# A change to a kernel

A Trainium2 kernel in raw Bass. Each change is traced through the code before it is run; then its result is given, and at the end why.

## The inputs

From the reference program:

~~~python
D_MODEL = 1024
BATCH = 1
SEQ = 256
DEPTH = 1
N_MEM = 256
ATTN_HEADS = 8
ATTN_HEAD_DIM = D_MODEL // 16
DILATED_PATTERNS = ((128, 1), (512, 4), (2048, 16))
RET_HEADS = 4
RET_QK_DIM = D_MODEL // 16
RET_V_DIM = D_MODEL // 8
RET_CHUNK = 128
RET_BASE_EXP = 5
ATTN_WIDTH = ATTN_HEADS * ATTN_HEAD_DIM
RET_QK_WIDTH = RET_HEADS * RET_QK_DIM
RET_V_WIDTH = RET_HEADS * RET_V_DIM
MIX_WIDTH = ATTN_WIDTH + RET_V_WIDTH
IN_PROJ_COLS = 3 * ATTN_WIDTH + 2 * RET_QK_WIDTH + 2 * RET_V_WIDTH
MEM_HEADS = 4
MEM_HEAD_DIM = D_MODEL // MEM_HEADS
N_GROUPS = 4
EXPERTS_PER_GROUP = 8
N_EXPERTS = N_GROUPS * EXPERTS_PER_GROUP
EXPERT_TOP_K = 2
EXPERT_FF = D_MODEL // 2
MOE_BLOCK = 128
NORM_EPS = 1e-6
GN_EPS = 1e-5
NEG_INF = -1e30
DEPTH_2 = 2
HEAD_DIM = 64
BLK = 128
GRID_W = 64
WIN_HEADS = 4
WIN_KV_HEADS = 2
WINDOW = 128
MLA_HEADS = 4
MLA_Q_RANK = 256
MLA_KV_RANK = 128
MLA_NOPE = 64
MLA_ROPE = 32
MLA_V = 64
AX_HEADS = 4
AX_KV_HEADS = 2
DIFF_HEADS = 4
DIFF_QK = 32
def setup_inputs(seed=0):
    out = dict(first_inputs(seed))
    for name, value in second_inputs(seed + 1).items():
        if name != "x":
            out[name + "_2"] = value
    return out
def setup_inputs(seed=0):
    import zlib
    import numpy as np
    out = dict(_drawn_inputs(seed))
    spreads = {}
    factors = {'attn_q_norm_w': 2.729,
     'mem_q_norm_w': 3.449,
     'mem_k_norm_w': 3.367,
     'win_sink_2': 8.0,
     'mla_q_norm_2': 8.0,
     'mla_kv_norm_2': 8.0,
     'ax_q_norm_2': 8.0,
     'ax_k_norm_2': 8.0,
     'diff_subln_2': 8.0}
    for name, (base, spread) in spreads.items():
        noise = np.random.default_rng([zlib.crc32(name.encode()), seed]).standard_normal(out[name].shape)
        drawn = base * np.exp(spread * noise) if base else spread * noise
        out[name] = jnp.asarray(drawn.astype(out[name].dtype))
    for name, factor in factors.items():
        out[name] = (out[name] * factor).astype(out[name].dtype)
    return out
~~~

## The kernel

This version passes the check below. Parts that the changes do not touch are left out, as marked.

~~~python
from contextlib import ExitStack
import numpy as np
import concourse.bass as bass
from concourse import mybir
F32 = mybir.dt.float32
F32R = mybir.dt.float32r
I32 = mybir.dt.int32
ALU = mybir.AluOpType
ACT = mybir.ActivationFunctionType
X = mybir.AxisListType.X
P = 128
S = 256
NT = S // P
D = 1024
KD = D // P
CH = 2048
# ... lines 17 to 24 left out
NE, EG, NG = 32, 8, 4
# ... lines 26 to 30 left out
LAYERS = 2
DFF = 2816
FT = DFF // P
# ... lines 34 to 51 left out
class Steps:
    def __init__(self, eng, sem):
        self.eng, self.sem, self.n, self.base = eng, sem, 0, 0
    def then(self, ins):
        ins.then_inc(self.sem, 1)
        self.n += 1
        return ins
    def sync(self):
        self.eng.wait_ge(self.sem, self.base + self.n)
    def link(self, ins):
        self.then(ins)
        self.sync()
# ... lines 64 to 66 left out
def build(nc, d_x, d_mem, d_w1, d_we, d_wf, d_w2, d_cT1, d_row1, d_wr, d_cT2, d_row2, d_ln, d_tab, d_bias, d_out):
    ctx = ExitStack()
    with ctx:
# ... lines 70 to 82 left out
        bias = sb("bias", [P, 8, NT, S])
        ident = sb("ident", [P, P])
        before = sb("before", [P, P])
# ... lines 86 to 97 left out
        zeros = sb("zeros", [P, 512], mybir.dt.bfloat16)
        minus_half = sb("minus_half", [P, 8])
        grows = sb("grows", [P, P])
        gcol = sb("gcol", [P, 3 * LAYERS, 2, KD])
# ... lines 102 to 117 left out
        xTh2 = at("xTh2", work + 36864, [P, KD, S], F32R)
# ... lines 119 to 147 left out
        whd = [at("whd0", work + 8192, [P, D], F32R), at("whd1", work + 36864, [P, D], F32R)]
        wlu = [at("wlu0", work + 53248, [P, CH], F32R), at("wlu1", work + 45056, [P, CH], F32R)]
        wld = [at("wld0", work + 61440, [P, D], F32R), at("wld1", work + 40960, [P, D], F32R)]
        xh = at("xh", work + 12288, [P, KD, S], F32R)
        xl = at("xl", work + 20480, [P, KD, S], F32R)
        xf = at("xf", work + 20480, [P, KD, S])
        hh = [at(f"hh{i}", bias_at + i * 1024, [P, S], F32R) for i in range(2)]
        hl = [at(f"hl{i}", bias_at + 2048 + i * 1024, [P, S], F32R) for i in range(2)]
        sg = at("sg", bias_at + 4096, [P, 2, S])
        hf = at("hf", bias_at + 6144, [P, 2, S])
# ... lines 158 to 168 left out
        bank = [ctx.enter_context(nc.psum_tensor(f"bank{i}", [P, 512], F32)) for i in range(8)]
        def sem(name):
            return ctx.enter_context(nc.semaphore(name))
# ... lines 172 to 197 left out
        var_ok = sem("var_ok")
# ... lines 199 to 202 left out
        t_ps = sem("t_ps")
        t_out = sem("t_out")
# ... lines 205 to 241 left out
        xh_ok = sem("xh_ok")
        wh_ok = sem("wh_ok")
        wl_ok = sem("wl_ok")
        f_gu = sem("f_gu")
        f_sg = sem("f_sg")
        f_h = sem("f_h")
# ... lines 248 to 259 left out
        f_hv = sem("f_hv")
        rows_in = sem("rows_in")
        gcol_ps = sem("gcol_ps")
        gcol_ok = sem("gcol_ok")
        f_bk = sem("f_bk")
        w_bk = sem("w_bk")
        m_bk = sem("m_bk")
# ... lines 267 to 272 stand in the diff
        rs_sq, rsm = small[:, 2:4], small[:, 6:8]
        ssk = small[:, 236:244].rearrange("p (h t) -> p h t", t=NT)
        rsk = small[:, 244:252].rearrange("p (h t) -> p h t", t=NT)
        ssq = small[:, 8:40].rearrange("p (t h) -> p t h", t=NT)
        rsq = small[:, 40:72].rearrange("p (t h) -> p t h", t=NT)
        nmax = small[:, 72:76].rearrange("p (b t) -> p b t", b=2)
# ... lines 279 to 283 left out
        mean = small[:, 156:160].rearrange("p (t k) -> p t k", t=NT)
# ... lines 285 to 288 left out
        nmean, nmr = small[:, 232:233], small[:, 233:234]
        def tok(i):
            return slice(i * P, (i + 1) * P)
        class Unit:
            def __init__(self, q, k, v, scale, out, bias=None, sink=None, half=None):
                self.q, self.k, self.v, self.scale, self.out = q, k, v, scale, out
                self.bias, self.sink, self.half = bias, sink, half
                self.dv = v[0].shape[-1]
        def head_rows(T, blk, first, n):
            return [T[first:first + n, blk, tok(i)] for i in range(NT)], T[first:first + n, blk, :]
# ... lines 299 to 381 left out
        def high1_of(act, n):
# ... lines 383 to 385 left out
            act.activation(high1[n % 2], slot[n % SLOTS1], ACT.Copy).then_inc(dh_ok, 1)
# ... lines 387 to 394 left out
        def run2(l, r):
            chunks = [range(0, PART2[3]), range(PART2[4], DENSE2)][r]
            land = [dense_ready(l, c) for c in chunks]
            done = l * (DENSE2 - 1) + DENSE1 + r * PART2[3]
# ... lines 399 to 402 left out
        def act_high(act, run, c):
# ... lines 404 to 409 left out
            act.activation(run.highs[c % 2][:, 0:n], slot[run.slots[c]][:, 0:n], ACT.Copy).then_inc(dh_ok, 1)
        def low(eng, run, c, step=None):
            eng.wait_ge(dh_ok, run.high + (c + 1))
# ... lines 413 to 419 left out
        def act_high_T(act, run, weights=None):
            for j in range(4):
                act.wait_ge(t_ps, run.t + (j + 1))
                if weights is None:
                    ins = act.activation(xTh[:, 2 * j:2 * j + 2].rearrange("p k s -> p (k s)"), bank[4 + j][:], ACT.Copy)
                else:
                    for b in range(2):
                        k = 2 * j + b
                        ins = act.activation(xTh[:, k], bank[4 + j][:, b * S:(b + 1) * S], ACT.Copy,
                                             scale=weights[:, k:k + 1])
                ins.then_inc(th_ok, 1)
        def dve_low_T(dve, run, dst, weights=None):
            for j in range(4):
# ... lines 433 to 441 left out
                ins.then_inc(t_out, 1)
# ... lines 443 to 465 left out
        def pe_moe(pe, tokens):
            pe.wait_ge(t_out, 38)
# ... lines 468 to 566 left out
        def act_moe(act, st):
# ... lines 568 to 571 left out
            for j in (0, 2):
                act.wait_ge(t_ps, 34 + j + 1)
# ... lines 574 to 582 left out
            act.activation(gcol[:].rearrange("p j a k -> p (j a k)"), bank[7][:, 0:3 * LAYERS * 2 * KD], ACT.Copy).then_inc(gcol_ok, 1)
            def silu(it, e):
                act.wait_ge(e_used, it * 24 + LAST[e, "u"])
                act.activation(hact[:, e % 2], bank[4 + e % 2][:, 0:P], ACT.Silu).then_inc(m_sg, 1)
            def hidden_T(it, e):
                act.wait_ge(m_hp, it * 4 + (e + 1))
                act.activation(hTe[:, e % 2], bank[7][:, 0:P], ACT.Copy).then_inc(m_hT, 1)
            def out(it, e):
                out_rows(act, it, e, (0, 1), lambda o, i: act.activation(o, i, ACT.Copy), m_yA)
            def turn(it):
                act.wait_ge(m_st, it + 1)
                act.wait_ge(m_sc, it + 1)
                act.activation(sT[:], bank[7][:, 0:S], ACT.Copy).then_inc(m_sT, 1)
# ... lines 596 to 613 left out
        def dve_moe(dve, st):
            for j in (1, 3):
                dve.wait_ge(t_ps, 34 + j + 1)
                dve.tensor_tensor(xT[:, 2 * j:2 * j + 2, :], bank[T_MO[j]][:].rearrange("p (b s) -> p b s", b=2),
                                  bc(colw[:, 8, 2 * j:2 * j + 2], S), ALU.mult).then_inc(t_out, 2)
# ... lines 619 to 650 left out
            dve.tensor_reduce(ggate, gd, X, ALU.add).then_inc(r_ok, 1)
# ... lines 652 to 680 left out
            dve.tensor_scalar(last_turn[:], gs[:, 47:48], -1.0, None, ALU.add).then_inc(n_ok, 1)
            dve.tensor_scalar(last_pair_at[:], gs[:, 47:48], 0.5, -1.0, ALU.mult, ALU.add).then_inc(n_ok, 1)
# ... lines 683 to 723 left out
        FFN_W = 2 * FT
        POW2, VAR1, VAR2 = 8, 6, 8
# ... lines 726 to 732 left out
        def layer_loads(sp, last_pair):
            for p in range(2):
                sp.sem_inc(f_land[p], 16)
            for l in range(LAYERS):
                for f in range(2):
                    g = l * 2 + f
                    def tile(v, p):
                        sp.wait_ge(f_land[p], (g * (FT // 2) + v // 2 + 1) * 16)
                        sp.dma_start(ring[:, ring_tile(v):ring_tile(v) + FTW], d_wf[g * FT + v]).then_inc(f_land[p], 16)
                    for v in range(FSLOTS):
# ... lines 743 to 745 left out
                        elif f == 0:
                            sp.wait_ge(wl_ok, g * FFN_W + (2 * last_tile[(v + RING0) % FSLOTS] + 2))
# ... lines 748 to 750 left out
                    with sp.Fori(FSLOTS // 2, FT // 2) as i:
                        for p in range(2):
                            sp.wait_ge(wl_ok, i * 4 + (g * FFN_W + 2 * p + FFN_W + 2 - 2 * FSLOTS))
                            sp.wait_ge(f_land[p], (i + (g * (FT // 2) + 1)) * 16)
                            sp.dma_start(ring[:, bass.ds(ring_tile(i * 2 + p), FTW)],
                                         d_wf[i * 2 + (g * FT + p)]).then_inc(f_land[p], 16)
                    if f == 0:
                        for c in range(DENSE2):
                            s = dense_slot[c]
                            if c < SLOTS:
                                sp.wait_ge(wl_ok, g * FFN_W + (FFN_W + 2 * max(last_tile[q] for q in tiles_in(s)) + 2))
# ... lines 762 to 764 left out
        def ffn_high(act, g, t, p, down):
            dst, first = (whd[p], 2 * D) if down else (whu[p], 0)
            act.activation(dst[:], ring[:, bass.ds(ring_tile(t) + first, D if down else 2 * D)], ACT.Copy).then_inc(wh_ok, 1)
        def ffn_low(eng, t, p, down, done):
            src, dst, first = (whd[p], wld[p], 2 * D) if down else (whu[p], wlu[p], 0)
            eng.tensor_tensor(dst[:], ring[:, bass.ds(ring_tile(t) + first, D if down else 2 * D)], src[:].bitcast(F32),
                              ALU.subtract).then_inc(done, 1)
        def ffn_low_pieces(eng, t, p, done):
# ... lines 773 to 775 left out
            ins.then_inc(done, 1)
        def tile_landed(act, g, half, p):
            act.wait_ge(f_land[p], (half + (g * (FT // 2) + 2)) * 16)
# ... lines 779 to 784 left out
        def act_high_down(act, g):
            if g >= 1:
                act.wait_ge(f_dn, g * (FT + 1))
            ffn_high(act, g, 0, 0, True)
        def dve_first(dve, g):
            dve.wait_ge(wh_ok, g * FFN_W + 1)
            ffn_low(dve, 0, 0, False, wl_ok)
        def pool_second(pool, g):
            pool.wait_ge(wl_ok, (g + 1) * FFN_W + 1)
            pool.wait_ge(wh_ok, g * FFN_W + 2)
            ffn_low_pieces(pool, 1, 1, pre_ok)
        def pool_affine(pool, st, j, after):
            pool.wait_ge(*after)
            pool.wait_ge(t_ps, NORM_T[j] + 4)
            pool.wait_ge(ln_in, (j + 1) * 16)
            for i in range(NT):
                for c in range(2):
                    cols = slice(c * 512, (c + 1) * 512)
                    st.then(pool.tensor_tensor(x[:, i, cols], x[:, i, cols], ln[:, 0, cols], ALU.mult))
            st.sync()
            for i in range(NT):
                for c in range(2):
                    cols = slice(c * 512, (c + 1) * 512)
                    ins = pool.tensor_tensor(x[:, i, cols], x[:, i, cols], ln[:, 1, cols], ALU.add)
                    if i + c < 2:
                        st.then(ins)
# ... lines 811 to 816 stand in the diff
            ins.then_inc(f_dn, 1)
        def pe_norm_T(pe, j, tb, clear=False):
            pe_keep(pe, 7, 12)
            for i in range(NT):
                for b in range(KD):
                    if i == 0 and b == 0:
# ... lines 823 to 834 left out
                    if i == NT - 1 and b % 2 == 1:
                        ins.then_inc(t_ps, 1)
        def pe_ffn(pe, l, f):
# ... lines 838 to 844 left out
            xb = 4 * (g + (g + 1) // 2)
            def up(t, p):
                pe.wait_ge(wl_ok, t * 2 + (g * FFN_W + FFN_W + 1))
                for m in range(2):
                    for k in range(KD):
                        cols = slice(k * 2 * P + m * P, k * 2 * P + (m + 1) * P)
                        for n, (w, v) in enumerate(((whu, xh), (whu, xl), (wlu, xh))):
                            ins = pe.matmul(bank[4 + p][:, m * S:(m + 1) * S], w[p][:, cols], v[:, k],
                                            start=(k == 0 and n == 0), stop=(k == KD - 1 and n == 2))
                ins.then_inc(f_gu, 1)
            def up_first():
                pe.wait_ge(wl_ok, g * FFN_W + FFN_W + 1)
                if g == 0:
                    pe.wait_ge(t_out, tb + 1)
# ... lines 859 to 872 stand in the diff
            def down_into(t, p, b, done=None):
                for v, w in ((hh, whd), (hl, whd), (hh, wld)):
                    ins = pe.matmul(bank[b][:], v[p][:, tok(b // 2)], w[p][:, b % 2 * 512:(b % 2 + 1) * 512],
                                    start=False, stop=False, skip_group_check=True)
                if done is not None:
                    ins.then_inc(done, 1)
                return ins
            def down_ready(t):
                pe.wait_ge(f_h, t + (g * FT + 1))
                pe.wait_ge(wl_ok, t * 2 + (g * FFN_W + FFN_W + 2))
            def down(t, p):
                down_ready(t)
                for i in range(NT):
                    for v, w in ((hh, whd), (hl, whd), (hh, wld)):
                        for c in range(2):
                            ins = pe.matmul(bank[2 * i + c][:], v[p][:, tok(i)], w[p][:, c * 512:(c + 1) * 512],
# ... lines 889 to 904 stand in the diff
        def act_ffn(act, st, l, f):
            g = l * 2 + f
            tb = l * T2 + (T1 + (0 if f == 0 else T2 - 4))
            if g == 0:
                act_second(act, 0)
                for j in range(4):
                    act.wait_ge(t_ps, tb + (j + 1))
                    act.activation(xh[:, 2 * j:2 * j + 2].rearrange("p k s -> p (k s)"), bank[4 + j][:], ACT.Copy)\
                       .then_inc(xh_ok, 1)
                act_high_down(act, 0)
            else:
# ... lines 916 to 931 stand in the diff
            load_ln(act, j)
            if f == 0:
                act_high(act, run2(l, 0), 0)
            silu(FT - 2, 0)
            down_free(FT - 2)
            ffn_high(act, g, FT - 1, 1, True)
            if f == 1 and l < LAYERS - 1:
                act_first(act, g + 1)
            silu(FT - 1, 1)
# ... lines 941 to 944 left out
        def dve_ffn(dve, st, l, f):
            g = l * 2 + f
            tb = l * T2 + (T1 + (0 if f == 0 else T2 - 4))
            if g == 0:
                for j in range(4):
                    dve.wait_ge(t_ps, tb + (j + 1))
                    dve.wait_ge(xh_ok, j + 1)
                    dve.tensor_tensor(xl[:, 2 * j:2 * j + 2].rearrange("p k s -> p (k s)"), bank[4 + j][:],
# ... lines 953 to 959 stand in the diff
            dve.memset(small[:, 234:235], 0.0).then_inc(wl_ok, 1)
            def low(t, p, down):
                dve.wait_ge(wh_ok, t * 2 + (g * FFN_W + (2 if down else 1)))
# ... lines 963 to 978 stand in the diff
                dve_first(dve, g + 1)
            hidden(FT - 1, 1)
        def load_ln(act, j):
            act.dma_start(ln[:].rearrange("p a d -> p (a d)"), d_ln[j]).then_inc(ln_in, 16)
        def norm_sums(dve, st, j, scale, waits, between=None):
            st.sync()
            if j > 0:
                dve.wait_ge(xp_ok, j)
            for b in range(4):
                i, c = b // 2, b % 2
                part = x[:, i, c * 512:(c + 1) * 512]
                dve.wait_ge(*waits[b])
                st.link(dve.scalar_tensor_tensor(part, part, ALPHA / scale, bank[b][:], ALU.mult, ALU.add))
                st.then(dve.bn_stats(bn[:, i, c], part))
# ... lines 993 to 1001 stand in the diff
            return POW1 + j // 3 * POW2 + (1, 5, 7)[j % 3]
        def layer_norm(dve, st, j, scale, waits):
            norm_sums(dve, st, j, scale, waits)
            dve.wait_ge(pow_ok, norm_pow(j) + 1)
            for c in range(2):
                part = x[:, 1, c * 512:(c + 1) * 512]
# ... lines 1008 to 1040 stand in the diff
        def last_norm(dve, st, j, scale, waits):
            norm_sums(dve, st, j, scale, waits)
            dve.wait_ge(ln_in, (j + 1) * 16)
            for i in range(NT):
                st.then(dve.scalar_tensor_tensor(x[:, i], x[:, i], mean[:, i, 0:1], ln[:, 0], ALU.subtract, ALU.mult))
            st.sync()
            for i in range(NT):
                dve.wait_ge(pow_ok, norm_pow(j) + i)
                dve.scalar_tensor_tensor(x[:, i], x[:, i], rs[:, i:i + 1], ln[:, 1], ALU.mult, ALU.add)\
# ... lines 1050 to 1054 left out
        def pe_layers(pe, tokens):
            for l in range(LAYERS):
# ... lines 1057 to 1059 left out
                for n in range(3):
# ... lines 1061 to 1063 left out
                    pe_part(pe, run2(l, 0), n, xTh2, xl, n, *((tb, None, l * 12 + 5) if n == 0 else ()))
                pe.wait_ge(den_a, l * 3 + (DENA1 + 2))
                pe.wait_ge(den_v, l * 3 + (DENV1 + 2))
                def group(n, b):
# ... lines 1068 to 1070 left out
                    ins.then_inc(t_ps, 1)
                def latents(blocks, b):
# ... lines 1073 to 1076 left out
                    ins.then_inc(t_ps, 1)
# ... lines 1078 to 1090 left out
                def between(u):
# ... lines 1092 to 1095 left out
                    if u == 1:
                        pe.wait_ge(t_out, tb + 7)
                        latents((2,), 6)
                    if u == 2:
                        pe.wait_ge(d_land[s], landed)
                        pe.wait_ge(t_out, tb + 9)
# ... lines 1102 to 1119 left out
                    if 9 <= u < 13:
                        j = u - 9
                        pe.wait_ge(t_out, tb + 10 + j)
# ... lines 1123 to 1126 left out
                        ins.then_inc(t_ps, 1)
                def before_scores(u):
                    if u in QK_READY:
                        pe.wait_ge(t_out, tb + QK_READY[u])
                pe.wait_ge(ta_out, l + 1)
                pe.wait_ge(t_out, tb + 6)
# ... lines 1133 to 1142 left out
        def act_layers(act, st):
            for l in range(LAYERS):
# ... lines 1145 to 1160 left out
                act.dma_start(bias[:].rearrange("p h t s -> p (h t s)"), d_bias[1]).then_inc(bias_in, 16)
# ... lines 1162 to 1165 left out
                act.wait_ge(t_ps, tb + 5)
                act.activation(qkT2[:, 0:2].rearrange("p k s -> p (k s)"), bank[4][:], ACT.Copy).then_inc(ta_out, 1)
# ... lines 1168 to 1170 left out
                def between(u):
                    if u in (2, 3):
                        i = u - 2
                        act.wait_ge(mla_ps, l * 3 + i + 1)
                        act.activation(qm[:, i].rearrange("p h d -> p (h d)"), bank[7 - i][:, 0:BH * BQ], ACT.Copy)\
                           .then_inc(c_a, 1)
                act_units(act, units2, lg2, l * UNITS2 + UNITS1, old=1, between=between)
                act.wait_ge(dh_ok, run.high + 1)
# ... lines 1179 to 1188 left out
                act_norm(act, st, l * 3 + 1)
                act_ffn(act, st, l, 1)
        def dve_layers(dve, st):
            for l in range(LAYERS):
                dve_ffn(dve, st, l, 0)
                tb = l * T2 + (T1 + 4)
# ... lines 1195 to 1201 stand in the diff
                st.link(dve.tensor_tensor(prod, lp[:, :, 0], lp[:, :, 1], ALU.mult))
                dve.tensor_reduce(lam2, prod, X, ALU.add).then_inc(lam_in, 1)
                def squares():
                    dve.wait_ge(den_a, l * 3 + (DENA1 + 1))
                    dve.wait_ge(den_v, l * 3 + (DENV1 + 1))
                    for i in range(NT):
                        lat, ax = tmp2[:, 0:384], tmp2[:, 384:768]
                        st.then(dve.tensor_tensor(lat, proj2[:, i, CQ:CQ + 384], proj2[:, i, CQ:CQ + 384], ALU.mult))
                        st.link(dve.tensor_tensor(ax, proj2[:, i, C0:C0 + 384], proj2[:, i, C0:C0 + 384], ALU.mult))
                        st.then(dve.tensor_reduce(ssq[:, i, 0:1], lat[:, 0:QW], X, ALU.add))
                        st.then(dve.tensor_reduce(ssq[:, i, 1:2], lat[:, QW:384], X, ALU.add))
                        st.link(dve.tensor_reduce(ssq[:, i, 2:8], ax.rearrange("p (h d) -> p h d", h=6), X, ALU.add))
                    for a, b, width in ((0, 1, QW), (1, 2, KVW), (2, 8, 64)):
                        ins = dve.tensor_scalar(rsq[:, :, a:b], ssq[:, :, a:b], 1.0 / width, EPS2, ALU.mult, ALU.add)
                        if a < 2:
                            st.then(ins)
                    ins.then_inc(var_ok, 1)
                def scales():
                    dve.wait_ge(pow_ok, l * POW2 + (POW1 + 3))
                    for i in range(NT):
                        st.then(dve.tensor_scalar(proj2[:, i, CQ:CQ + QW], proj2[:, i, CQ:CQ + QW], rsq[:, i, 0:1], None, ALU.mult))
                        ins = dve.tensor_scalar(proj2[:, i, CQ + QW:CQ + 384], proj2[:, i, CQ + QW:CQ + 384],
                                                rsq[:, i, 1:2], None, ALU.mult)
                        if i < NT - 1:
                            st.then(ins)
                    st.sync()
                    ins.then_inc(t_src, 1)
                    for i in range(NT):
                        ax = proj2[:, i, C0:C0 + 384].rearrange("p (h d) -> p h d", h=6)
                        st.then(dve.tensor_tensor(ax, ax, bc(rsq[:, i, 2:8], 64), ALU.mult))
                    st.sync()
                    for i in range(NT):
                        ins = dve.tensor_tensor(proj2[:, i, C0:C0 + 384], proj2[:, i, C0:C0 + 384], row2[:, 0:384], ALU.mult)
                        if i < NT - 1:
                            st.link(ins)
                    ins.then_inc(ax_ok, 1)
                def project(c):
# ... lines 1239 to 1245 stand in the diff
                                                          proj2[:, 1, n * D:n * D + width], width)
                        for n, width in enumerate((D, D, W3))])
                def group(n, b, inc=1, scale=1.0):
                    dve.wait_ge(t_ps, tb + (n + 5 if n < 3 else n + 7))
                    dve.tensor_scalar(qkT2[:, 2 * n:2 * n + 2].rearrange("p k s -> p (k s)"), bank[b][:], scale, None,
                                      ALU.mult).then_inc(t_out, inc)
                def latents(first, n, b, at_t):
                    dve.wait_ge(t_ps, at_t)
                    dve.tensor_tensor(cT[:, first:first + n], bank[b][:, 0:n * S].rearrange("p (b s) -> p b s", b=n),
                                      bc(colw2[:, KD + first:KD + first + n], S), ALU.mult).then_inc(t_out, 1)
                def keys_values(i, b):
                    dve.wait_ge(*((mla_ps, l * 3 + 3), (d_used, used + PART2[4]))[i])
                    kv = bank[b][:].rearrange("p (h d) -> p h d", h=BH)
                    st.then(dve.tensor_copy(km[:, i, :, 0:64], kv[:, :, 0:64]))
# ... lines 1260 to 1262 left out
                def between(u):
# ... lines 1264 to 1279 left out
                    if 9 <= u < 13:
                        j = u - 9
                        dve.wait_ge(t_ps, tb + (12 + j))
                        at_b = 10 + 4 * (j % 2) + 2 * (j // 2)
                        dve.tensor_scalar(qkT2[0:BQ, at_b:at_b + 2, :],
                                          bank[7 - j % 2][0:BQ].rearrange("p (b s) -> p b s", b=2),
                                          (BQ ** -0.5, 1.0)[j % 2], None, ALU.mult).then_inc(t_out, 1)
                    if u == DIFF_DONE + 1:
# ... lines 1288 to 1291 left out
                        dve.tensor_scalar(rsq[:, :, 0:4], ssq[:, :, 0:4], 1.0 / 64, EPS2, ALU.mult, ALU.add).then_inc(var_ok, 1)
# ... lines 1293 to 1310 left out
                waits = [(f_bk, l * 6 + 3 + b + 1) for b in range(3)] + [(f_dn, (l * 2 + 2) * (FT + 1))]
                (layer_norm if l < LAYERS - 1 else last_norm)(dve, st, l * 3 + 2, 0.5, waits)
        def pool_layers(pool, st):
# ... lines 1314 to 1326 left out
            for l in range(LAYERS):
# ... lines 1328 to 1335 left out
                for i in range(NT):
                    pool.wait_ge(var_ok, l * VAR2 + (VAR1 + 1 + i))
                    inverse_root(pool, rs[:, i:i + 1])
                pool_affine(pool, st, l * 3, (t_out, tb + 4))
                pool.wait_ge(var_ok, l * VAR2 + (VAR1 + 3))
# ... lines 1341 to 1365 left out
                pool.wait_ge(var_ok, l * VAR2 + (VAR1 + 4))
# ... lines 1367 to 1369 left out
                pool.wait_ge(t_ps, tb + 15)
# ... lines 1371 to 1380 left out
                for i in range(NT):
                    pool.wait_ge(var_ok, l * VAR2 + (VAR1 + 5 + i))
# ... lines 1383 to 1386 left out
                for i in range(NT):
                    pool.wait_ge(var_ok, l * VAR2 + (VAR1 + 7 + i))
                    inverse_root(pool, rs[:, i:i + 1])
        @block.sync
        def _(sp):
# ... lines 1392 to 1420 left out
            for dst, src in loads:
                sp.dma_start(dst[:] if not isinstance(dst, bass.AP) else dst, src).then_inc(consts_in, 16)
# ... lines 1423 to 1425 left out
            for n in range(3, DENSE1):
                dense_chunk(n)
                if n == 7:
                    sp.dma_start(bias[:], d_bias[0]).then_inc(bias_in, 16)
# ... lines 1430 to 1435 left out
            for free in (12, 13, 0, 1, 2, 3, 10, 11, 14, 15, 4, 16, 17, 5, 6, 8, 7, 9, 18, 19, 20):
# ... lines 1437 to 1446 left out
                elif free < ESLOTS + 2:
                    sp.wait_ge(t_ps, 34)
# ... lines 1449 to 1460 left out
            with sp.Fori(0, last_pair) as prev:
# ... lines 1462 to 1469 left out
        def pe_T(pe, srcs, base, rows=P):
            for j in range(0, len(srcs), 2):
                n = j // 2
                if n >= 4:
                    pe.wait_ge(t_out, base + (n - 3))
# ... lines 1475 to 1477 left out
                ins.then_inc(t_ps, 1)
        def pe_tiles_T(pe, src, base, wait0, wait1, keep=16):
            pe_keep(pe, 7, keep)
            for i, (ready, value) in enumerate((wait0, wait1)):
                pe.wait_ge(ready, value)
                for b in range(KD):
                    ins = pe.transpose(bank[4 + b // 2][:, (b % 2) * S + i * P:(b % 2) * S + (i + 1) * P],
                                       src[:, i, b * P:(b + 1) * P], ident[:])
                    if i == NT - 1 and b % 2 == 1:
                        ins.then_inc(t_ps, 1)
        def pe_part(pe, run, part, xh, xl, n, tb=None, banks=None, tops=None):
            sel = 4 * (n % 2)
            end, width = run.parts[part]
            first = run.parts[part - 1][0] if part else 0
            halves = range(0, width, 512)
# ... lines 1493 to 1499 stand in the diff
                    pe.wait_ge(dlp_ok, run.low_p + (c + 1))
                else:
                    pe.wait_ge(dlv_ok, run.low_v + (c - 1))
                per = KD // (end - first)
                wh, wl = (w[:, 0:per * width].rearrange("p (k n) -> p k n", k=per)
                          for w in (run.highs[c % 2], slot_r[run.slots[c]]))
                def products(kk, i, columns, passes=range(3)):
                    k = (c - first) * per + kk
                    for m in passes:
                        v, w = ((xh, wh), (xh, wl), (xl, wh))[m]
                        for c0 in columns:
                            c1 = min(c0 + 512, width)
                            ins = pe.matmul(bank[sel + 2 * i + c0 // 512][:, 0:c1 - c0], v[:, k, tok(i)],
                                            w[:, kk, c0:c1], start=(k == 0 and m == 0),
                                            stop=(k == KD - 1 and m == 2))
                    return ins
                if split:
                    for passes in ((0, 1), (2,)):
# ... lines 1518 to 1523 stand in the diff
                    for kk in range(per):
                        for i in range(NT):
                            ins = products(kk, i, halves)
                else:
                    for i in range(NT):
                        for c0 in halves:
                            for kk in range(per):
                                ins = products(kk, i, [c0])
# ... lines 1532 to 1534 left out
                            elif i == 0:
# ... lines 1536 to 1543 left out
        def pe_dense1(pe, n0, banks, xl, chunks=range(4), tb=None, staggered=True):
            for c in chunks:
                n = n0 + c
                if tb is not None:
                    pe.wait_ge(t_out, tb + c + 1)
                pe.wait_ge(*low_at(n))
                wh, wl = (w.rearrange("p (k n) -> p k n", k=2) for w in (high1[n % 2], slot_r[n % SLOTS1]))
                def products(kk, i, columns):
                    k = 2 * c + kk
                    for m, (v, w) in enumerate(((xTh, wh), (xTh, wl), (xl, wh))):
                        for h in columns:
                            ins = pe.matmul(bank[banks[2 * i + h]][:], v[:, k, tok(i)], w[:, kk, h * 512:(h + 1) * 512],
# ... lines 1556 to 1581 left out
        def pe_rows_T(pe, src, banks, waits):
            for i in range(NT):
                for b in range(KD):
# ... lines 1585 to 1588 left out
                    if i == NT - 1 and b % 2 == 1:
                        ins.then_inc(t_ps, 1)
        def pe_pair_T(pe, srcs, b):
# ... lines 1592 to 1594 left out
            ins.then_inc(t_ps, 1)
        def act_high_pair(act, t, b, dst, j, weights):
            act.wait_ge(t_ps, t)
            for h in range(2):
                k = 2 * j + h
                ins = act.activation(dst[:, k], bank[b][:, h * S:(h + 1) * S], ACT.Copy,
                                     scale=1.0 if weights is None else weights[:, k:k + 1])
            ins.then_inc(th_ok, 1)
        def dve_low_pair(dve, th, b, high, dst, j, weights):
# ... lines 1604 to 1609 left out
            ins.then_inc(t_out, 1)
        def act_memory(act, n, h, b, key):
            act.wait_ge(d_used, n + 1)
            act.wait_ge(pow_ok, 2)
            if not key:
                act.wait_ge(t_ps, 27 + h)
# ... lines 1616 to 1629 left out
        def dve_key_T(dve, h):
            dve.wait_ge(t_ps, 27 + h)
            dve.tensor_tensor(mkT[:, 2 * h:2 * h + 2, :], bank[KEY_T[h]][:].rearrange("p (b s) -> p b s", b=2),
                              bc(colw[:, 2, 2 * h:2 * h + 2], S), ALU.mult).then_inc(t_out, 1)
# ... lines 1634 to 1650 left out
        def dve_T(dve, dst, nblocks, base, weights=None, rows=P):
            for j in range(0, nblocks, 2):
                b = min(2, nblocks - j)
                dve.wait_ge(t_ps, base + (j // 2 + 1))
# ... lines 1655 to 1659 left out
                ins.then_inc(t_out, 1)
# ... lines 1661 to 1713 left out
        def act_units(act, units, lg, n0, old=0, between=None):
            for u, unit in enumerate(units):
# ... lines 1716 to 1721 left out
                for i in range(NT):
                    if unit.bias is None:
                        src, dst, scale = bank[b][:, i * S:(i + 1) * S], lg[:, b, i, 0:S], unit.scale
                    else:
                        w = S + (unit.sink is not None)
                        src = dst = lg[:, b, i, 0:w]
                        scale = 1.0
# ... lines 1729 to 1734 left out
                act.activation(pT_at[:, b].rearrange("p t s -> p (t s)"), bank[2 + b][:], ACT.Copy).then_inc(pt_ok, 1)
# ... lines 1736 to 1770 left out
        def dve_units(dve, st, units, lg, n0, old=0, between=None):
# ... lines 1772 to 1805 left out
        def _(pool):
# ... lines 1807 to 1811 left out
            def heads(k, n, width):
                pool.wait_ge(var_ok, k)
# ... lines 1814 to 1823 left out
            for h in range(RH):
                pool.wait_ge(var_ok, 2 + h)
# ... lines 1826 to 1841 left out
        def _(pe):
# ... lines 1843 to 1849 left out
            pe.wait_ge(t_out, 4)
            pe_rows_T(pe, memt, T_IN, [(mem_in, 16)] * 4)
            pe_dense1(pe, IN1, BANKS_IN[0], xTl0, range(2, 4), staggered=False)
            pe.wait_ge(t_out, 8)
# ... lines 1854 to 1864 left out
            for j in range(4, 6):
                pe.wait_ge(t_out, 8 + j - 3)
# ... lines 1867 to 1870 left out
            pe.wait_ge(t_out, 14)
# ... lines 1872 to 1907 left out
            def scores(u):
                pe.wait_ge(ex_ok, AH + u - 1)
                pe.wait_ge(t_out, (27, 28, 29, 30)[u])
# ... lines 1911 to 1913 left out
            def probs_T(u):
                pe.wait_ge(pt_ok, AH + u - 1)
                if u == 0:
                    pe.wait_ge(t_out, 29)
                pe_probs_T(pe, u, AH + u, lg1, 0)
            def values(u):
                pe.wait_ge(o_ok, AH + u - 1)
                pe.wait_ge(mu_ok, MH + u + 1)
                if u == 1:
                    pe.wait_ge(t_out, 30)
                pe_values(pe, u, AH + u, units1[AH + u], 0)
            def memory_values(h):
                if h < 2:
                    pe.wait_ge(t_out, 28)
# ... lines 1928 to 1968 left out
        def _(act):
# ... lines 1970 to 2013 left out
            act.activation(proj[:, :, 2560:3072], proj[:, :, 2560:3072], ACT.Silu).then_inc(gate_ok, 1)
# ... lines 2015 to 2044 left out
            for h in range(2):
                act.wait_ge(*((w_bk, 3), (half_ok, 5))[h])
                act.activation(mq[:, 0, h * 512:(h + 1) * 512], bank[BANKS_MQ[h]][:], ACT.Copy).then_inc(mq_bk, 1)
# ... lines 2048 to 2055 left out
            def exponentials(u):
# ... lines 2057 to 2060 left out
                for i in range(NT):
                    ins = act.activation(lg1[:, b, i, 0:S], bank[b][:, i * S:(i + 1) * S], ACT.Exp, bias=nmax[:, b, i:i + 1],
                                         scale=rsq[:, i, u:u + 1], accum_out=den[:, b, i:i + 1])
                ins.then_inc(ex_ok, 1)
            def probs(u):
# ... lines 2066 to 2068 left out
                act.activation(pT_at[:, b].rearrange("p t s -> p (t s)"), bank[2 + b][:], ACT.Copy).then_inc(pt_ok, 1)
# ... lines 2070 to 2083 left out
        def _(dve):
            st = Steps(dve, dve_step)
            dve.sem_inc(wl_ok, 2 * FT)
            dve.memset(zeros[:], 0.0).then_inc(z_ok, 1)
# ... lines 2088 to 2099 left out
            def qk_T(j):
                dve.wait_ge(t_ps, 9 + j)
                dve.tensor_tensor(qkT[:, 2 * j:2 * j + 2, :], bank[T_IN[j % 4]][:].rearrange("p (b s) -> p b s", b=2),
                                  bc(colw[:, 3:5].rearrange("p a b -> p (a b)")[:, 2 * j:2 * j + 2], S), ALU.mult).then_inc(t_out, 1)
# ... lines 2104 to 2119 left out
            qk_squares(1).then_inc(var_ok, 1)
# ... lines 2121 to 2143 left out
            dve.tensor_scalar(lt[:, 2], lt[:, 1], 1.0, None, ALU.add).then_inc(lgam, 1)
# ... lines 2145 to 2148 left out
            def exponents(h):
# ... lines 2150 to 2152 left out
                dve.scalar_tensor_tensor(dec[:, h % 2], rel[:, 1], lgm[:, RH + h:RH + h + 1], dec[:, h % 2],
                                         ALU.mult, ALU.add).then_inc(rd_in, 1)
# ... lines 2155 to 2159 left out
            def ret_out(h):
# ... lines 2161 to 2168 left out
                ins.then_inc(var_ok, 1)
# ... lines 2170 to 2219 left out
            def mq_T(j):
                dve.wait_ge(t_ps, 23 + j)
                dve.tensor_tensor(mqT[:, 2 * j:2 * j + 2, :], bank[T_MQ[j]][:].rearrange("p (b s) -> p b s", b=2),
                                  bc(colw[:, 7, 2 * j:2 * j + 2], S), ALU.mult).then_inc(t_out, 1)
# ... lines 2224 to 2235 left out
            ins.then_inc(var_ok, 1)
# ... lines 2237 to 2276 left out
def lay_out(a):
# ... lines 2278 to 2292 left out
    up = a["w_exp_up"][0].reshape(NE, 4, 2, P, 4, P)
    gu = np.stack([gate, up], 5).transpose(0, 1, 3, 2, 4, 5, 6).reshape(NE, 4, P, CH)
    down = a["w_exp_down"][0].reshape(NE, 2, 2, P, D).transpose(0, 1, 3, 2, 4).reshape(NE, 2, P, CH)
# ... lines 2296 to 2302 left out
    cols = np.concatenate([ob + np.arange(416), oc + q64, oc + np.arange(256, 512),
# ... lines 2304 to 2371 left out
~~~

## The check

Each version is built for the chip and then run in the instruction-level simulator with its race detector on. The run must end, and the outputs must be finite and agree with the reference within bounds. A version can fail by a data race, a semaphore race, a deadlock, NaN or inf, wrong values, a read of memory that it has not written, or a refusal by the build. The simulator fills memory that was never written with NaN and refuses most reads of bytes that still belong to an earlier tile.

## Change 1, to the kernel above

~~~diff
--- before.py
+++ after.py
@@ -267,6 +267,7 @@
         xc_ok = sem("xc_ok")
         xf_ok = sem("xf_ok")
         xp_ok = sem("xp_ok")
+        xk_ok = sem("xk_ok")
         pre_ok = sem("pre_ok")
         z_ok = sem("z_ok")
         ss, rs = small[:, 0:2], small[:, 4:6]
@@ -811,6 +812,8 @@
             st.sync()
             ins.then_inc(xp_ok, 1)
         NORM_T = [l * T2 + T1 + t for l in range(LAYERS) for t in (4, T2 - 4, T2)]
+        def gate_bank(t, p):
+            return bank[3 if isinstance(t, int) and t == 0 else 4 + p]
         def clear_sums(pe):
             for b in range(4):
                 ins = pe.matmul(bank[b][:], zeros[:, 0:P], zeros[:], start=True, stop=False, skip_group_check=True)
@@ -859,14 +862,15 @@
                 for low_x in (False, True):
                     for m in range(2):
                         for k in range(KD):
-                            if m == 0 and k % 2 == 0:
-                                if low_x:
-                                    pe.wait_ge(t_out, tb + (k // 2 + 1))
-                                else:
-                                    pe.wait_ge(xh_ok, xb + (k // 2 + 1))
+                            if m == 0 and low_x and k % 2 == 0:
+                                pe.wait_ge(t_out, tb + (k // 2 + 1))
+                            elif m == 0 and not low_x and k == 0 and g > 0:
+                                pe.wait_ge(xk_ok, l * 3 + (0 if f == 0 else 2))
+                            elif m == 0 and not low_x and (k == 1 or k % 2 == 0):
+                                pe.wait_ge(xh_ok, xb + (k // 2 + 1))
                             cols = slice(k * 2 * P + m * P, k * 2 * P + (m + 1) * P)
                             for w, v in (((whu, xl),) if low_x else ((whu, xh), (wlu, xh))):
-                                ins = pe.matmul(bank[4][:, m * S:(m + 1) * S], w[0][:, cols], v[:, k],
+                                ins = pe.matmul(gate_bank(0, 0)[:, m * S:(m + 1) * S], w[0][:, cols], v[:, k],
                                                 start=(not low_x and m == 0 and k == 0 and w is whu), stop=False,
                                                 skip_group_check=True)
                 ins.then_inc(f_gu, 1)
@@ -889,16 +893,29 @@
                                             start=False, stop=False, skip_group_check=True)
                 ins.then_inc(f_dn, 1)
             up_first()
-            with pe.Fori(0, FT // 2 - 1) as i:
+            up(1, 1)
+            down_ready(0)
+            pe.matmul(bank[3][:], zeros[:, 0:P], zeros[:], start=True, stop=False, skip_group_check=True)
+            down(0, 0)
+            up(2, 0)
+            down(1, 1)
+            with pe.Fori(1, FT // 2 - 1) as i:
                 for p in range(2):
                     up(i * 2 + (p + 1), 1 - p)
                     down(i * 2 + p, p)
             up(FT - 1, 1)
             down_ready(FT - 2)
-            for b in range(3):
-                down_into(FT - 2, 0, b)
-            down_ready(FT - 1)
-            for b in range(3):
+            down_into(FT - 2, 0, 0)
+            down_into(FT - 2, 0, 1)
+            pe.wait_ge(wl_ok, (FT - 1) * 2 + (g * FFN_W + FFN_W + 2))
+            pe.wait_ge(f_hv, (FT - 1) * 2 + (g * FT * 2 + 2))
+            for w in (whd, wld):
+                pe.matmul(bank[0][:], hh[1][:, tok(0)], w[1][:, 0:512], start=False, stop=False, skip_group_check=True)
+            pe.wait_ge(f_h, FT - 1 + (g * FT + 1))
+            pe.matmul(bank[0][:], hl[1][:, tok(0)], whd[1][:, 0:512], start=False, stop=False, skip_group_check=True)\
+              .then_inc(f_bk, 1)
+            down_into(FT - 2, 0, 2)
+            for b in (1, 2):
                 down_into(FT - 1, 1, b, f_bk)
             down_into(FT - 2, 0, 3, f_dn)
             down_into(FT - 1, 1, 3, f_dn)
@@ -916,16 +933,19 @@
                 act_norm_T(act, l * 3 + (f - 1 if f == 0 else 1), tb)
             def silu(t, p):
                 act.wait_ge(f_gu, t + (g * FT + 1))
-                act.activation(sg[:, p], bank[4 + p][:, 0:S], ACT.Silu).then_inc(f_sg, 1)
+                act.activation(sg[:, p], gate_bank(t, p)[:, 0:S], ACT.Silu).then_inc(f_sg, 1)
             def down_free(t):
                 act.wait_ge(f_dn, t + (g * (FT + 1) + 1))
-            with act.Fori(0, FT // 2 - 1) as i:
+            def tiles(i):
                 for p in range(2):
                     silu(i * 2 + p, p)
                     down_free(i * 2 + p)
                     ffn_high(act, g, i * 2 + (p + 1), 1 - p, True)
                     tile_landed(act, g, i + 1, p)
                     ffn_high(act, g, i * 2 + (p + 2), p, False)
+            tiles(0)
+            with act.Fori(1, FT // 2 - 1) as i:
+                tiles(i)
             j = l * 3 + 2 * f
             if j > 0:
                 act.wait_ge(xp_ok, j)
@@ -953,7 +973,7 @@
                                       xh[:, 2 * j:2 * j + 2].rearrange("p k s -> p (k s)").bitcast(F32),
                                       ALU.subtract).then_inc(t_out, 1)
             else:
-                dve_norm_T(dve, l * 3 + (f - 1 if f == 0 else 1), xh)
+                dve_norm_T(dve, l * 3 + (f - 1 if f == 0 else 1), xh, tb)
             dve.wait_ge(wh_ok, g * FFN_W + 3)
             ffn_low(dve, 0, 0, True, wl_ok)
             dve.wait_ge(pre_ok, g + 1)
@@ -963,16 +983,19 @@
                 ffn_low(dve, t, p, down, wl_ok)
             def hidden(t, p):
                 dve.wait_ge(f_sg, t + (g * FT + 1))
-                dve.tensor_tensor(hf[:, p], sg[:, p], bank[4 + p][:, S:2 * S], ALU.mult).then_inc(f_hv, 1)
+                dve.tensor_tensor(hf[:, p], sg[:, p], gate_bank(t, p)[:, S:2 * S], ALU.mult).then_inc(f_hv, 1)
                 dve.wait_ge(f_hv, t * 2 + (g * FT * 2 + 1))
                 dve.tensor_copy(hh[p][:], hf[:, p]).then_inc(f_hv, 1)
                 dve.wait_ge(f_hv, t * 2 + (g * FT * 2 + 2))
                 dve.tensor_tensor(hl[p][:], hf[:, p], hh[p][:].bitcast(F32), ALU.subtract).then_inc(f_h, 1)
-            with dve.Fori(0, FT // 2 - 1) as i:
+            def tiles(i):
                 for p in range(2):
                     hidden(i * 2 + p, p)
                     low(i * 2 + (p + 1), 1 - p, True)
                     low(i * 2 + (p + 2), p, False)
+            tiles(0)
+            with dve.Fori(1, FT // 2 - 1) as i:
+                tiles(i)
             hidden(FT - 2, 0)
             low(FT - 1, 1, True)
             if f == 1 and l < LAYERS - 1:
@@ -993,9 +1016,6 @@
                 if c == 1:
                     st.sync()
                     st.link(dve.bn_aggr(mean[:, i], bn[:, i].rearrange("p c k -> p (c k)")))
-                    if i == 0:
-                        st.then(dve.tensor_scalar(nmean, mean[:, 0, 0:1], -1.0, None, ALU.mult))
-                        st.sync()
                     dve.tensor_scalar(rs[:, i:i + 1], mean[:, i, 1:2], 1.0, EPS2 / scale ** 2, ALU.mult, ALU.add)\
                        .then_inc(var_ok, 1)
         def norm_pow(j):
@@ -1008,33 +1028,47 @@
                 dve.tensor_scalar(part, part, mean[:, 1, 0:1], rs[:, 1:2], ALU.subtract, ALU.mult)\
                    .then_inc((xc_ok, x_ok)[c], 1)
         def act_norm(act, st, j):
+            act.wait_ge(var_ok, j // 3 * VAR2 + VAR1 + (1, 5, 7)[j % 3])
+            st.link(act.activation(nmean, mean[:, 0, 0:1], ACT.Copy, scale=-1.0))
             act.wait_ge(pow_ok, norm_pow(j))
             st.link(act.activation(nmr, nmean, ACT.Copy, scale=rs[:, 0:1]))
             act.activation(x[:, 0], x[:, 0], ACT.Identity, bias=nmr, scale=rs[:, 0:1]).then_inc(x0_ok, 1)
         def act_norm_T(act, j, tb):
             act.wait_ge(gcol_ok, 1)
-            for k in range(KD):
-                if k % 2 == 0:
-                    act.wait_ge(t_ps, tb + (k // 2 + 1))
-                ins = act.activation(xf[:, k], bank[4 + k // 2][:, (k % 2) * S:(k % 2 + 1) * S], ACT.Identity,
-                                     bias=gcol[:, j, 1, k:k + 1], scale=gcol[:, j, 0, k:k + 1])
-                if k % 2 == 1:
-                    ins.then_inc(xf_ok, 1)
-        def dve_norm_T(dve, j, high, paired=False):
+            for q in (1, 0, 2, 3):
+                act.wait_ge(t_ps, tb + (q + 1))
+                if q == 0:
+                    act.wait_ge(xh_ok, j * 4 + 5)
+                for k in (2 * q, 2 * q + 1):
+                    ins = act.activation(xf[:, k], bank[4 + q][:, (k % 2) * S:(k % 2 + 1) * S], ACT.Identity,
+                                         bias=gcol[:, j, 1, k:k + 1], scale=gcol[:, j, 0, k:k + 1])
+                ins.then_inc(xf_ok, 1)
+        def dve_norm_T(dve, j, high, tb, paired=False):
             def pair(t, q):
                 return t[:, 2 * q:2 * q + 2].rearrange("p k s -> p (k s)")
+            def first_pair():
+                dve.wait_ge(t_ps, tb + 1)
+                for k, done in ((0, xk_ok), (1, xh_ok)):
+                    dve.tensor_scalar(high[:, k], bank[4][:, k * S:(k + 1) * S], gcol[:, j, 0, k:k + 1],
+                                      gcol[:, j, 1, k:k + 1], ALU.mult, ALU.add).then_inc(done, 1)
             def top(q):
-                dve.wait_ge(xf_ok, j * 4 + q + 1)
+                dve.wait_ge(xf_ok, j * 4 + (2, 1, 3, 4)[q])
                 dve.tensor_copy(pair(high, q), pair(xf, q)).then_inc(xh_ok, 1)
             def rest(q):
+                if q == 0:
+                    dve.wait_ge(xf_ok, j * 4 + 2)
                 dve.wait_ge(xh_ok, j * 4 + 4 + q + 1)
                 dve.tensor_tensor(pair(xl, q), pair(xf, q), pair(high, q).bitcast(F32), ALU.subtract).then_inc(t_out, 1)
+            first_pair()
+            top(1)
             if paired:
-                for q in range(4):
+                rest(0)
+                rest(1)
+                for q in (2, 3):
                     top(q)
                     rest(q)
             else:
-                for q in range(4):
+                for q in (2, 3):
                     top(q)
                 for q in range(4):
                     rest(q)
@@ -1195,7 +1229,7 @@
                 used = l * DENSE2 + DENSE1
                 run = run2(l, 0)
                 layer_norm(dve, st, l * 3, 0.5, [(f_bk, l * 6 + b + 1) for b in range(3)] + [(f_dn, (l * 2 + 1) * (FT + 1))])
-                dve_norm_T(dve, l * 3, xTh2, True)
+                dve_norm_T(dve, l * 3, xTh2, tb, True)
                 dve.wait_ge(row_in, (l + 1) * 32)
                 lp = row2[:, 388:516].rearrange("p (a b d) -> p a b d", a=2, b=2)
                 prod = tmp2[:, 0:64].rearrange("p (a d) -> p a d", a=2)
@@ -1239,7 +1273,7 @@
                     low(dve, run, c)
                     if c == 5:
                         squares()
-                    if c == 6:
+                    if c == 7:
                         scales()
                 stream(project, run, 2,
                        [lambda n=n, width=width: evac_dve(dve, n, used + PART2[n + 1],
@@ -1493,7 +1527,7 @@
             for c in range(first, end):
                 split = tops is not None and c == first
                 if split:
-                    pe.wait_ge(xh_ok, tops)
+                    pe.wait_ge(xk_ok, tops // 4)
                 elif tb is not None:
                     pe.wait_ge(t_out, tb + (c - first + 1))
                 if c < 2:
@@ -1518,6 +1552,8 @@
                         if passes == (2,):
                             pe.wait_ge(t_out, tb + 1)
                         for kk in range(per):
+                            if kk == 1 and passes == (0, 1):
+                                pe.wait_ge(xh_ok, tops)
                             for i in range(NT):
                                 ins = products(kk, i, halves, passes)
                 elif c < end - 1:
~~~

### Trace

1. Hunks in order.
 - `xk_ok` is a new semaphore.
 - `gate_bank(t, p)` returns bank 3 for a Python int 0, else bank 4+p.
 - `up_first` has new waits (`xk_ok`, `xh_ok`) and writes bank 3.
 - `pe_ffn` peels trip 0, re-clears bank 3 before `down(0, 0)`, and reorders the tail with a wait on `f_hv`.
 - `act_ffn` and `dve_ffn` peel trip 0 into `tiles(0)` and read `gate_bank`. The `dve_norm_T` calls gain `tb`.
 - `norm_sums` drops `nmean`; `act_norm` computes it after a `var_ok` wait.
 - `act_norm_T` takes q in order 1, 0, 2, 3. `dve_norm_T` gets `first_pair`, which reads bank 4 and `gcol`.
 - `scales()` moves from c == 6 to c == 7.
 - `pe_part` waits on `xk_ok` with `tops // 4`, then on `xh_ok` at kk == 1.

2. Is `xk_ok` counted right? It rises once per `dve_norm_T`. The calls are j = 0, 1 (g=1), 2 (g=2), 3, 4 (g=3), so it is j+1 after norm j. The waits in `up_first` are `l * 3 + (0 if f == 0 else 2)`: g=1 gives 2, g=2 gives 3, g=3 gives 5, all j+1. In `pe_part`, tops = l*12+5, so 5//4 = 1 (j=0) and 17//4 = 4 (j=3). All agree.

3. `xh_ok`: g=0 gives 4 from ACT. Each norm then gives 1 (k=1) plus `top` 1, 2, 3, again 4. Before norm j the value is 4+4j. `xb` is 8 for g=1 (j=1), 12 for g=2 (j=2) and 20 for g=3 (j=4), each 4+4j. Plane k=1 waits xb+1, met by the k=1 write; k=2 waits xb+2, met by `top(1)`. Plane k=0 has `xk_ok`. For g=0, k=0 falls through to the third branch and waits xb+1. `tops` is 4j+5, so kk=1 waits for the k=1 plane. All close.

4. `xf_ok`: ACT finishes q=1, 0, 2, 3 as counts 1, 2, 3, 4. `top(1)` waits 4j+1, `rest(0)` waits 4j+2, `top(2)` 4j+3, `top(3)` 4j+4. `rest(1)` needs xf pair 1 (count 1, seen) and `xh_ok` 4j+6, which is `top(1)`. `xf` and `xl` share work+20480, so `rest` runs in place on a pair; both inputs are complete. `t_out` still rises in pair order 0..3, also when paired.

5. Can the two engines block each other or collide on bank 4? `first_pair` needs only t_ps tb+1; ACT does q=1 first, then for q=0 waits `xh_ok` j*4+5, which `first_pair` supplies. There is no cycle. The Trainium skill's PSUM page makes even read with read on one bank × quadrant a collision; that wait puts both DVE reads of bank 4 before ACT's. DVE is strict FIFO on the same page, so the k=1 increment covers k=0. PE finishes bank 4 before tb+1.

6. Who wrote `gcol` before `first_pair` reads it? ACT in `act_moe`, with `gcol_ok`. DVE does not wait on that, but in g=0 it waited `xh_ok` and `f_sg` from later ACT instructions, and ACT is strict FIFO. Ordered. The operands are PSUM [P,S] and two [P,1] fp32 SBUF scalars, legal. DVE's rounding of mult and add may differ from ACT's, but `rest` subtracts the actual high from xf, so high+low still equals xf.

7. Does the earlier write into `high` hit live bytes? xTh2 at work+36864 overlays whd1 and wld1, last read by PE in tile 21, before the transposes that raise t_ps. ACT's and DVE's uses of them come before norm j. xh at work+12288..20480 is past whd0 (8192..12288). Pool's pre-loaded wlu1 starts at 45056, past both. PE's older reads of xh precede its transposes in order.

8. Bank 3 as gate bank. `up_first` starts with start=True on m=0, k=0, which clears the bank's bits; the m=1 columns then overwrite. Is it free? `clear_sums` writes bank 3 on the same engine; its call site is left out, yet `down_free(0)` makes ACT wait for its `f_dn` increment, and ordering against earlier readers was already needed there. If it ran after `up_first` it would clear the gate; the name `clear` in `pe_norm_T`, run before the FFN tiles, points the other way. This stays slightly open.

9. Readers: `silu(0, 0)` and `hidden(0, 0)` come from `tiles(0)` with t = 0*2+0, an int, so both take bank 3. t=1 is int but gives 5; t=20 gives 4. Loop values from 1 start at t=2, bank 4. PE `up(1, 1)` writes bank 5, after `up_first` has waited t_out tb+4, so ACT's read of bank 5 is done. `up(2, 0)` writes bank 4, after the same t_out.

10. Re-clear: `down_ready(0)` waits f_h g*22+1, raised by the last op of `hidden(0)`, after DVE's bank 3 read and, through f_sg, ACT's. The zero matmul then sets bits over zeros, and `down(0, 0)` adds. Nothing had been summed in bank 3. The f_dn total is 1 + 2 + 18 (i = 1..9) + 2 = 23 = FT+1, unchanged.

11. Tail: `f_hv` at g*44 + 44 is the count after tile 21's `tensor_copy` into hh[1]; only DVE raises it, in order. `wl_ok` has the value of `down_ready(21)`. hl[1] is read after f_h g*22+22. Bank 0 holds tiles 20 and 21 in full before its f_bk; banks 1 and 2 follow, bank 2 getting tile 20 first. Three f_bk per FFN, in bank order. The multiplications per bank are still three per tile.

12. `nmean`: ACT waits var_ok l*8+6+(1, 5, 7), the same numbers Pool uses for i=0. That increment comes after the linked `bn_aggr`. `st.link` separates nmean from nmr. DVE's mean[:, 1] is other bytes; mean[:, 0] of the next norm is behind x0_ok and the transposes. DVE's `rs` op had its inputs synced by `st.link(bn_aggr)`, so the removed sync loses nothing.

13. `scales()` at c=7: `squares()` at c=5 comes before. A D-wide part takes 8·1024/2048 = 4 chunks, so c=7 lies in the second part and exists. `low` for c=8 does not wait on t_src or ax_ok in the printed lines. `rsq` is next rewritten at DIFF_DONE + 1. The `stream` body is left out, but the call stays between the evacuations of parts 0 and 1.

14. `pe_part` split: kk=0 uses plane 0, kk=1 plane 1 after `xh_ok`; the pass with `xl` waits t_out tb+1. n=0 gives sel 0, banks 0..3, away from bank 4. No conflict.

15. No fault was found. The riskiest access is the gate of tile 0 in bank 3 against the down sums, closed by `down_ready(0)` followed by the zero matmul; next is DVE's read of bank 4 beside ACT's, closed by `act.wait_ge(xh_ok, j * 4 + 5)`. What remains is the hidden place of `clear_sums` and of `stream`. The forecast is a pass.

Verdict before the run: it passes the check (chance of passing: 85 in 100).

### Result

The version passed the check. It also gave the right result on a Trainium2 chip.

## Why change 1 passed

A near version failed with a data race:

~~~text
PsumBankConflict: PSUM bank conflict (core 0): PE WRITE(bank4) and the earlier DVE READ(bank4) both use PSUM bank 4, partitions 0-31, and nothing orders them: the earlier instruction is DVE instruction #717 and engine PE is only synchronized with DVE instructions through #716.
[cut]
~~~

From that version to this one (the hunks that bear on the fault; 3 others are left out):

~~~diff
--- before.py
+++ after.py
@@ -813,4 +813,6 @@
             ins.then_inc(xp_ok, 1)
         NORM_T = [l * T2 + T1 + t for l in range(LAYERS) for t in (4, T2 - 4, T2)]
+        def gate_bank(t, p):
+            return bank[3 if isinstance(t, int) and t == 0 else 4 + p]
         def clear_sums(pe):
             for b in range(4):
@@ -869,5 +871,5 @@
                             cols = slice(k * 2 * P + m * P, k * 2 * P + (m + 1) * P)
                             for w, v in (((whu, xl),) if low_x else ((whu, xh), (wlu, xh))):
-                                ins = pe.matmul(bank[4][:, m * S:(m + 1) * S], w[0][:, cols], v[:, k],
+                                ins = pe.matmul(gate_bank(0, 0)[:, m * S:(m + 1) * S], w[0][:, cols], v[:, k],
                                                 start=(not low_x and m == 0 and k == 0 and w is whu), stop=False,
                                                 skip_group_check=True)
@@ -892,5 +894,11 @@
                 ins.then_inc(f_dn, 1)
             up_first()
-            with pe.Fori(0, FT // 2 - 1) as i:
+            up(1, 1)
+            down_ready(0)
+            pe.matmul(bank[3][:], zeros[:, 0:P], zeros[:], start=True, stop=False, skip_group_check=True)
+            down(0, 0)
+            up(2, 0)
+            down(1, 1)
+            with pe.Fori(1, FT // 2 - 1) as i:
                 for p in range(2):
                     up(i * 2 + (p + 1), 1 - p)
~~~

The place most likely to break is the first matmul of `up_first` for g > 0. Beside `wl_ok` at the head of `up_first`, it waits only for `pe.wait_ge(xk_ok, l * 3 + (0 if f == 0 else 2))`. `first_pair` raises `xk_ok` after reading the k = 0 half of `bank[4]`; its k = 1 read of the same bank follows and raises `xh_ok`. At that matmul PE is therefore ordered after the first DVE read and not the second.

The near version wrote `bank[4][:, m * S:(m + 1) * S]` there. Its message fits: PE writes bank 4, the unordered DVE read is #717, and PE is synchronized only through #716. Likely #716 is the k = 0 read and #717 the k = 1 read; the message does not name the lines. Disjoint columns give no protection: the skill's PSUM page makes any two engines on one bank × quadrant a collision.

In this version the write goes to `gate_bank(0, 0)`, bank 3. Bank 4 is next written by `up(2, 0)`, after `up_first` has waited for `xh_ok` and `t_out`. The borrowed bank then returns to the sums: `down_ready(0)` waits for tile 0's hidden values, and a matmul of zeros with `start=True` restarts bank 3 before `down(0, 0)`.

The trace in hindsight. The forecast was right. Step 9 decides it: `up(2, 0)` is the next PE write to bank 4 and comes after `t_out`; step 10 closes the return of bank 3. The trace never states that `xk_ok` alone leaves DVE's k = 1 read of bank 4 open when the first matmul starts, which is the reason for moving the gate; step 5 orders DVE's and ACT's reads of bank 4 and says of PE only that its transposes there finish before tb+1. Step 8 left the place of `clear_sums` open, and step 13 rested on the unprinted body of `stream`. The passing run settles both for the checker, and the chip's right result agrees.

To carry over. When a wait on a PSUM reader is split so that PE may start after the first of several reads, check that the bank PE writes next is not the bank still being read, even at other columns. If an accumulation bank is borrowed, check that its readers finish and its sums restart before the first add.
